# A change to a kernel

A Trainium2 kernel in raw Bass. Each change is traced through the code before it is run; then its result is given, and at the end why.

## The inputs

From the reference program:

~~~python
D_MODEL = 1024
BATCH = 1
SEQ = 512
DEPTH = 1
CHUNK = 64
N_META = 16
Q_BLOCK = 128
HEAD_DIM = 64
N_HEADS_FOX = 8
N_HEADS_SB = 8
WIDTH_FOX = N_HEADS_FOX * HEAD_DIM
WIDTH_SB = N_HEADS_SB * HEAD_DIM
D_FF = 2816
CONV_WIDTH = 3
EPS = 1e-6
SPLIT_SIZES = (WIDTH_FOX, WIDTH_FOX, WIDTH_FOX, N_HEADS_FOX,
               WIDTH_SB, WIDTH_SB, WIDTH_SB, D_MODEL, D_MODEL)
PROJ_WIDTH = sum(SPLIT_SIZES)
SPLIT_POINTS = tuple(sum(SPLIT_SIZES[:i + 1]) for i in range(len(SPLIT_SIZES) - 1))
GRID_W = 64
ATTN_HEADS = 8
ATTN_KV_HEADS = 2
ATTN_HEAD_DIM = 64
ATTN_WIDTH = ATTN_HEADS * ATTN_HEAD_DIM
KV_WIDTH = ATTN_KV_HEADS * ATTN_HEAD_DIM
ROPE_THETA = 10000.0
MLSTM_HEADS = 4
MLSTM_HEAD_DIM = 128
MLSTM_WIDTH = MLSTM_HEADS * MLSTM_HEAD_DIM
MLSTM_CHUNK = 64
CONV_WIDTH_2 = 5
N_GATES = 4 * MLSTM_HEADS
FORGET_BIAS_LO = 3.0
FORGET_BIAS_HI = 6.0
MIX_WIDTH = ATTN_WIDTH + MLSTM_WIDTH
IN_PROJ_WIDTH = ATTN_WIDTH + 2 * KV_WIDTH + 4 * MLSTM_WIDTH + N_GATES
def setup_inputs(seed=0):
    out = dict(first_inputs(seed))
    for name, value in second_inputs(seed + 1).items():
        if name != "x":
            out[name + "_2"] = value
    return out
def setup_inputs(seed=0):
    import zlib
    import numpy as np
    out = dict(_drawn_inputs(seed))
    spreads = {}
    factors = {'conv_b': 3.401,
     'b_ada_2': 2.848,
     'norm_mix_g_2': 8.0,
     'q_norm_g_2': 8.0,
     'k_norm_g_2': 8.0,
     'conv_b_2': 200.0,
     'mlstm_norm_g_2': 32.52,
     'norm_ffn_g_2': 6.052,
     'final_norm_g_2': 22.935}
    for name, (base, spread) in spreads.items():
        noise = np.random.default_rng([zlib.crc32(name.encode()), seed]).standard_normal(out[name].shape)
        drawn = base * np.exp(spread * noise) if base else spread * noise
        out[name] = jnp.asarray(drawn.astype(out[name].dtype))
    for name, factor in factors.items():
        out[name] = (out[name] * factor).astype(out[name].dtype)
    return out
~~~

## The kernel

This version passes the check below. Parts that the changes do not touch are left out, as marked.

~~~python
from contextlib import ExitStack
import numpy as np
import concourse.bass as bass
from concourse import mybir
F = mybir.dt.float32
R = mybir.dt.float32r
ALU = mybir.AluOpType
ACT = mybir.ActivationFunctionType
AX = mybir.AxisListType
P = 128
T1 = 528
Q0 = 12
TQ = T1 - Q0
T2 = 512
CH = 2048
# ... lines 16 to 34 left out
NCON = _at
# ... lines 36 to 127 left out
NORM_N = (T1, TQ, TQ, T2, T2, T2, T2)
DIRECT = ((), (7,), (6, 7), (7,), (4, 5, 6, 7), (), (6, 7))
SUM0 = [sum(max(7 - len(d), 0) for d in DIRECT[:i]) for i in range(8)]
# ... lines 131 to 176 left out
def build(nc, W, XT, VECS, CONS, ROPE, OUT):
    with ExitStack() as ctx:
        S = {n: ctx.enter_context(nc.semaphore(n)) for n in SEMS + DMA_SEMS}
# ... lines 180 to 188 left out
        con = sb(ctx, [P, NCON])
# ... lines 190 to 196 left out
        rcol = sb(ctx, [P, 8])
# ... lines 198 to 204 left out
        rst = sb(ctx, [P, T1])
        sq = [sb(ctx, [P, T1]) for _ in range(2)]
# ... lines 207 to 284 left out
        sig = sb(b2, [P, 4, T2])
# ... lines 286 to 295 left out
        srow = sig[0:2, 0, :]
# ... lines 297 to 301 left out
        cv = [rst[:, 0:T2 + 4], tmp[1][:, 0:T2 + 4]]
        r_sq = [sq[0][:, 0:T2], sq[1][:, 0:T2], sig[:, 1, :]]
        r_rs = [tmp[i][:, 0:T2] for i in range(2)]
        hm = [sq[i][:, 0:T2] for i in range(2)]
# ... lines 306 to 333 left out
        gc = rst[:, 0:T2]
        fcol, frow = vec[:, VEC["g0"] + 4:VEC["g0"] + 6], tmp[1][0:2, 0:256]
        gp = [sq[i][:, 0:T2] for i in range(2)]
        wfh, wfl = whi[:, :, :].rearrange("p a n -> p (a n)"), wlo[:, :, :].rearrange("p a n -> p (a n)")
        dmod = gm1[:, 0:4]
        G, Gt, Gu = sq[0][:, 0:T2], sq[1][:, 0:T2], tmp[0][:, 0:T2]
        cf, cu, cs = sq[0][0:8, :], sq[1][0:8, :], tmp[0][0:8, :]
# ... lines 341 to 343 left out
        def bank(b, n, rows=slice(0, P), off=0):
            return psf[rows, 512 * b + off:512 * b + off + n]
# ... lines 346 to 356 left out
        def C(name, rows=P):
            a, b = CON[name]
            return con[0:rows, a:b]
# ... lines 360 to 367 left out
        def norm_acc(i):
            return (tmp[1] if i in (2, 4) else rst)[:, 0:NORM_N[i]]
# ... lines 370 to 377 left out
        def _(sp_):
# ... lines 379 to 404 left out
            sp_.dma_start(con[:, :], CONS).then_inc(S["d_con"], 16)
# ... lines 406 to 430 left out
        @block.gpsimd
        def _(po):
# ... lines 433 to 439 stand in the diff
            rstd(2, 5)
            po.wait_ge(S["ev_dn_a"], 4)
# ... lines 442 to 444 left out
            for n in range(5):
                c = rcq[:, 8 * n:8 * n + 8]
                po.wait_ge(S["r_eps"], n + 1)
                po.tensor_tensor(c, c, half[:, 0:8], ALU.pow).then_inc(S["r_pow"], 1)
            for hd in range(4):
                po.wait_ge(S["tl_q"], hd + 1)
                po.tensor_tensor(scol[:, 0:4], scol[:, 0:4], half[:, 0:4], ALU.pow).then_inc(S["tl_pow"], 1)
# ... lines 452 to 454 left out
        def _(pe):
# ... lines 456 to 460 left out
            def three(out, wh, wl, xh, xl, first, last):
                pe.matmul(out, wh, xh, start=first, stop=False)
                pe.matmul(out, wh, xl, start=False, stop=False)
                return pe.matmul(out, wl, xh, start=False, stop=last)
            def tile(w, i, m, kt, xh, xl, c0, parts, b, xl_need=None):
                for q, n in enumerate(parts):
                    a = c0 + sum(parts[:q])
# ... lines 468 to 474 left out
            def wide_tiles(w, xh, xl, c0, parts, bs, xl_base, done):
                for k in range(8):
                    if xl_base is not None:
                        pe.wait_ge(S["xl"], xl_base + k + 1)
                    for i, b in enumerate(bs):
                        for q, n in enumerate(parts):
                            a = c0 + sum(parts[:q])
# ... lines 482 to 495 left out
            def col_stat(src, n, b, first, rhs, off=0):
                for j, (a, _) in enumerate(col_tiles(n)):
                    ins = pe.matmul(bank(b, 1, off=off + j), src[:, a:a + 128], rhs, start=(first and j == 0), stop=True,
                                    skip_group_check=True)
                return ins
            def col_spread(b, n, col):
                for j, (a, w) in enumerate(col_tiles(n)):
                    ins = pe.matmul(bank(b, w, off=128 * j), col[:, j:j + 1].to_broadcast([P, P]),
                                    C("id")[:, 128 - w:128], start=(j % 4 == 0), stop=True, skip_group_check=True)
                return ins
            def norm_sums(i, b, off=0):
                n = NORM_N[i]
                pe.wait_ge(S["sum"], SUM0[i + 1])
                col_stat(norm_acc(i), n, b, True, C("o1024")[:, 0:1], off).then_inc(S["col"], 1)
            def norm_sum_of(i, b, k, off=0):
# ... lines 511 to 530 stand in the diff
                                    C("id")[:, 128 - m:128], start=True, stop=True, skip_group_check=True)
                return ins
            H2 = (264, 264)
# ... lines 534 to 557 left out
            norm_sums(0, 7, 264)
            tile(w, 0, 128, 8, xuh, xul, 264, H2[1:], 5).then_inc(S["mm_qk"], 1)
            pe.wait_ge(S["pow"], 1)
            spread_aside(T1).then_inc(S["spr"], 1)
# ... lines 562 to 581 left out
            def fox_scores(n):
# ... lines 583 to 599 left out
                else:
                    p, t = divmod(n - 2, 4)
                    L = 128 * t + 128
# ... lines 603 to 606 left out
                    for x in range(2):
                        pe.matmul(bank(4 + x, L), selr[:, 2 * p + x:2 * p + x + 1].to_broadcast([P, P]), ct[:, 0:L],
# ... lines 609 to 612 left out
            def fox_turn(n, x):
# ... lines 614 to 620 left out
                if n < 2 and x == 1:
                    ins = pe.transpose(bank(6, P, slice(0, 16)), b[:, 1, 0:16], C("id"))
                else:
                    for j in range(4 if n < 2 else (n - 2) % 4 + 1):
                        ins = pe.transpose(bank(6, P, off=128 * j), b[:, x, 128 * j:128 * j + 128], C("id"))
# ... lines 626 to 681 left out
            HQ = (TQ // 2, TQ // 2)
            def sb_scores(n):
# ... lines 684 to 702 left out
                else:
                    p, t = divmod(n - 2, 4)
                    L = 128 * t + 128
# ... lines 706 to 713 left out
            def sb_turn(n, x):
# ... lines 715 to 722 left out
                if n < 2 and x == 1:
                    ins = pe.transpose(bank(6, P, slice(0, 16)), b[:, 1, 0:16], C("id"))
                else:
                    for j in range(4 if n < 2 else (n - 2) % 4 + 1):
                        ins = pe.transpose(bank(6, P, off=128 * j), b[:, x, 128 * j:128 * j + 128], C("id"))
# ... lines 728 to 754 left out
            def ada_sums(g, b, col):
                pe.wait_ge(S["a_acc"], 8 * (g + 1))
                for j in range(4):
                    ins = pe.matmul(bank(b, 1, off=col + j), acc_of(g)[:, 128 * j:128 * j + 128], C("one")[:, 0:1],
# ... lines 759 to 824 left out
                    pe.wait_ge(S["ev_wo_a"] if j % 2 else S["ev_wo_d"], j // 2)
                    tile(w, i, 128, 8, mh, ml, 0, HQ, 2 * (j % 2)).then_inc(S["mm_wout"], 1)
            def up1():
# ... lines 828 to 838 stand in the diff
                    x = w if z < 2 else up1()
                    for q in range(2):
                        cols, a = slice(128 * (z % 2), 128 * (z % 2) + 128), q * HQ[0]
# ... lines 842 to 845 left out
                if k == 6:
                    norm_sums(2, 7, 264)
            w = up1()
            norm_sum_of(2, 7, 6, 264)
            norm_sum_of(2, 7, 7, 264)
            for q in range(2):
                for k in range(8):
                    ins = three(bank(6 + q, HQ[q]), w[0][:, k, 128:256], w[1][:, k, 128:256],
# ... lines 854 to 860 stand in the diff
                for i in range(2):
                    j = 2 * c + i
                    pe.wait_ge(S["up_c"], j - 3)
# ... lines 864 to 907 left out
                    ins = pe.matmul(bank(5, 256, slice(0, 2), off=256 * z), shr[:, k, :], w[1][:, k, :], start=False,
                                    stop=(k == 7), skip_group_check=True)
                ins.then_inc(S["mm_q2"], 1)
# ... lines 911 to 921 stand in the diff
                pe.wait_ge(S["xl"], 25 + k)
                for b, c in ((1, 0), (2, 128)):
                    ins = three(bank(b, T2), w[0][:, k, c:c + 128], w[1][:, k, c:c + 128], xmh[:, k, :], xml[:, k, :],
# ... lines 925 to 929 left out
                if k == 4:
                    norm_sums(4, 7)
                if k >= 5:
                    norm_sum_of(4, 7, k - 1)
            ins.then_inc(S["mm_q2"], 1)
            norm_sum_of(4, 7, 7)
            w2 = weights(AT["kq", 0], 8)
            shift_rows(1, w2)
            norm_spread(4, 7)
            pe.wait_ge(S["ev_q2"], 1)
            for j in range(4):
                ins = pe.matmul(bank(6, 1, off=j), srow[:, 128 * j:128 * j + 128], C("one", 2), start=(j == 0), stop=True,
                                skip_group_check=True)
            ins.then_inc(S["mm_q2"], 1)
            def rope_norm(n):
# ... lines 945 to 947 left out
                for t in range(4):
                    ins = pe.matmul(bank(6, 2, off=8 * n + 2 * t), r_sq[n % 3][:, 128 * t:128 * t + 128], C("hsel"),
                                    start=(t == 0), stop=True, skip_group_check=True)
                ins.then_inc(S["r_col"], 1)
            def rope_turn(n):
# ... lines 953 to 955 left out
                pe.matmul(bank(7, T2), C("perm"), qk2[:, QT[n], :], start=True, stop=True).then_inc(S["r_pm"], 1)
# ... lines 957 to 984 left out
            def gqa_turn(u, x):
# ... lines 986 to 993 left out
                for j in range(4):
                    ins = pe.transpose(bank(6, P, off=128 * j), gqb[u % 2][:, x, 128 * j:128 * j + 128], C("id"))
# ... lines 996 to 1012 left out
            def beside_attention(f, part):
                nonlocal w
                if part == 0:
# ... lines 1016 to 1021 left out
                    elif f <= 6:
                        pe.wait_ge(S["ev_o2"], f - 2)
# ... lines 1024 to 1048 left out
            def gate_columns():
                pe.wait_ge(S["cv_c"], 3)
                for d in range(2):
                    pe.wait_ge(S["row_t"], 4 * d + 4)
                    for i in range(4):
                        for c0, rw in ((0, rowt[3 * d]), (32, rowt[3 * d + 2])):
                            ins = pe.transpose(bank(1, 4, off=c0 + 16 * d + 4 * i), rw[:, 128 * i:128 * i + 128],
                                               C("id", 4)[:, 0:4])
                ins.then_inc(S["mm_gt"], 1)
            def prep(hd, piece):
# ... lines 1059 to 1072 left out
                else:
# ... lines 1074 to 1081 left out
                    pe.matmul(bank(5 if hd == 0 and d == 1 else 2, T2), selr[:, hd:hd + 1].to_broadcast([P, P]),
# ... lines 1083 to 1205 left out
            for k in range(8):
# ... lines 1207 to 1220 left out
                if k == 1:
                    pe.wait_ge(S["tl_y"], 4)
                    norm_sums(5, 7)
                if k == 4:
                    norm_spread(5, 7)
            for c in range(1, FAST):
# ... lines 1227 to 1237 left out
                if c == 1:
                    pe.wait_ge(S["ev_w2b"], 8)
                    for k in range(8):
# ... lines 1241 to 1245 left out
                        if k == 1:
                            pe.wait_ge(S["cst"], 14)
                            for i in range(2):
                                ins = pe.matmul(bank(4, 1, off=i), frow[:, 128 * i:128 * i + 128], C("one", 2),
# ... lines 1250 to 1291 left out
            def turn_out(ks, ts):
                for t in ts:
                    for k in ks:
                        ins = pe.transpose(bank(2 * t + k // 4, 128, off=128 * (k % 4)), xg[:, k, 128 * t:128 * t + 128],
                                           C("id"))
                ins.then_inc(S["spr"], 1)
# ... lines 1298 to 1302 left out
            norm_sums(6, 3, 384)
            norm_sum_of(6, 3, 6, 384)
            norm_sum_of(6, 3, 7, 384)
# ... lines 1306 to 1309 left out
            pe.wait_ge(S["eps"], 7)
# ... lines 1311 to 1314 left out
        def _(ac):
# ... lines 1316 to 1329 left out
            def square(i, k, src, split_src=False):
                n, d = NORM_N[i], DIRECT[i]
                if len(d) == 8:
                    if k >= 2:
                        ac.wait_ge(S["col"], COL0[i] + k - 1)
                elif k == 0:
                    ac.activation(norm_acc(i), src, ACT.Square).then_inc(S["sq"], 1)
                    return
                elif k >= 3 and k - 2 in d:
                    ac.wait_ge(S["col"], COL0[i] + 2 + d.index(k - 2))
                elif k >= 3:
                    ac.wait_ge(S["sum"], SUM0[i] + k - 2)
                out = sq[k % 2][:, 0:n]
                ac.activation(halves(out) if split_src else out, src, ACT.Square).then_inc(S["sq"], 1)
            def eps(i, b, off=0):
                a, z = CON["eps"]
                nc_ = (NORM_N[i] + 127) // 128
                ac.wait_ge(S["col"], COL0[i + 1])
# ... lines 1348 to 1355 stand in the diff
            def spread_aside(i):
                n = NORM_N[i]
                ac.wait_ge(S["spr"], i + 1)
                ac.activation(rst[:, 0:512].rearrange("p (b n) -> p b n", b=4), ps[:, 0:4, 264:392], ACT.Copy)
                ac.activation(rst[:, 512:n], bank(3, n - 512, off=392), ACT.Copy).then_inc(S["rst"], 1)
            def apply_norm(a, n, shift, xh, k0=0, k1=8):
                for k in range(k0, k1):
# ... lines 1363 to 1365 left out
                    else:
                        ac.activation(xh[:, k, 0:n], tmp[k % 2][:, 0:n], ACT.Identity, bias=shift(k)).then_inc(S["xh"], 1)
            for k in range(8):
                ac.dma_start(h[:, k, :], XT[k]).then_inc(S[f"d_h{k}"], 16)
            for k in range(8):
# ... lines 1371 to 1377 left out
                ac.activation(xuh[:, k, :], h[:, k, :], ACT.Copy, scale=V("g0", k)).then_inc(S["xh"], 1)
# ... lines 1379 to 1384 left out
            eps(0, 7, 264)
            spread_aside(0)
            ac.activation(ct[:, :], con[:, 0:T1], ACT.Copy, scale=0.0).then_inc(S["cst"], 1)
            ac.activation(idr[:, :], C("id"), ACT.Copy).then_inc(S["cst"], 1)
# ... lines 1389 to 1392 left out
            ac.activation(mr_s[:, :], C("b_s"), ACT.Copy).then_inc(S["cst"], 1)
            ac.activation(mr_tos[:, :], C("b_tos"), ACT.Copy).then_inc(S["cst"], 1)
            ac.activation(mr_s32[:, :], C("b_s32"), ACT.Copy).then_inc(S["cst"], 1)
            ac.activation(mr_l32[:, :], C("b_l32"), ACT.Copy).then_inc(S["cst"], 1)
            ac.activation(selr[:, :], C("sel2"), ACT.Copy).then_inc(S["cst"], 1)
            ac.activation(sel4[:, :].rearrange("p (a n) -> p a n", a=8), C("sel2").unsqueeze(2).to_broadcast([P, 8, 32]),
# ... lines 1399 to 1401 left out
            def evac_qk(g):
# ... lines 1403 to 1405 left out
                ac.activation(halves(qkb[:, g - 8, :]), pair(2, 264), ACT.Copy, scale=0.125 if g < 12 else 1.0
                              ).then_inc(S["ev_qk_a"], 1)
            def evac_v(c, t):
                if t % 2 == 0:
                    return
                dst, col, m = (va, 256 * c, min(P, T1 - 128 * t)) if c < 2 else (vb, 256 * (c - 2), min(P, T1 - 128 * t))
                ac.wait_ge(S["mm_v"], 5 * c + t + 1)
                ac.activation(dst[0:m, t, col:col + 256], bank(t % 4, 256, slice(0, m)), ACT.Copy
                              ).then_inc(S["ev_v_a"], 1)
            split(AT["f", 0] + 1)
            ac.wait_ge(S["sum"], 7)
            ac.wait_ge(S["mm_f"], 1)
            ac.activation(halves(cf), ps[0:8, 4:6, 0:264], ACT.Identity, bias=V("bf")[0:8, :]).then_inc(S["f_a"], 1)
# ... lines 1419 to 1423 left out
            ac.activation(cs, cs, ACT.Exp, scale=-1.0).then_inc(S["f_a"], 1)
            ac.wait_ge(S["f_a"], 3)
            ac.activation(cu, cs, ACT.Ln, bias=1.0).then_inc(S["f_a"], 1)
# ... lines 1427 to 1433 left out
            def fox_exp(n):
# ... lines 1435 to 1438 left out
                if n < 2:
                    ac.activation(b[:, :, :].rearrange("p a n -> p (a n)")[:, 0:T1], bank(4, T1), ACT.Exp,
                                  bias=fxmn[:, n:n + 1], scale=-1.0, accum_out=fxrs[:, n:n + 1]).then_inc(S["fx_ex"], 1)
                else:
                    L = 128 * ((n - 2) % 4) + 128
                    for x in range(2):
                        c = 2 * n + x
                        ac.activation(b[:, x, 0:L], bank(4 + x, L), ACT.Exp, bias=fxmn[:, c:c + 1], scale=-1.0,
                                      accum_out=fxrs[:, c:c + 1]).then_inc(S["fx_ex"], 1)
            def fox_turned(n):
                L = 512 if n < 2 else 128 * ((n - 2) % 4) + 128
# ... lines 1450 to 1453 left out
            def fox_normalise(n):
                L, c = (512, n) if n < 2 else (128 * ((n - 2) % 4) + 128, 2 * n)
                ac.wait_ge(S["fx_ri"], n + 1)
                ac.activation(fxb[n % 2][:, 0, 0:L], fxb[n % 2][:, 0, 0:L], ACT.Copy, scale=fxri[:, c:c + 1]
# ... lines 1458 to 1486 left out
            def sb_sigmoids(n):
                if n < 2:
                    src, dst = bank(2 + 2 * n, T1), [b[n][:, :, :].rearrange("p a n -> p (a n)")[:, 0:T1] for b in (kp, kq)]
                else:
                    L = 128 * ((n - 2) % 4) + 128
                    src, dst = pair(2 + 2 * (n % 2), L), [b[n % 2][:, :, 0:L] for b in (kp, kq)]
# ... lines 1493 to 1497 left out
                ac.activation(dst[1], src, ACT.Sigmoid, scale=-1.0).then_inc(S["k_sg"], 1)
                ac.activation(dst[0], src, ACT.Sigmoid).then_inc(S["k_sg"], 1)
            def sb_turned(n):
                L = 512 if n < 2 else 128 * ((n - 2) % 4) + 128
# ... lines 1502 to 1517 left out
            def fill_b(f):
                kind, n = FILL_B[f]
                if kind == "gate":
# ... lines 1521 to 1523 left out
                    ac.activation(halves(gt[n % 4][:, :]), pair(0 if f < 20 else (2, 4, 6)[(f - 20) % 3], TQ // 2),
# ... lines 1525 to 1552 left out
            for c in range(4):
                split(AT["wout", c] + 1)
                for i in range(2):
                    j = 2 * c + i
                    if j == 7:
# ... lines 1558 to 1560 left out
                        square(1, j, pair(2, TQ // 2), True)
                    if j % 2:
                        ac.wait_ge(S["mm_wout"], j + 1)
                        ac.activation(halves(mo[:, j, 0:TQ]), pair(2, TQ // 2), ACT.Copy).then_inc(S["ev_wo_a"], 1)
                        ac.wait_ge(S["ev_wo_a"], (j + 1) // 2)
                    else:
                        ac.wait_ge(S["ev_wo_d"], j // 2 + 1)
# ... lines 1568 to 1573 stand in the diff
                ac.activation(x2h[:, k, :], h[:, k, Q0:T1], ACT.Copy, scale=V("g2", k)).then_inc(S["xh"], 1)
                square(2, k, h[:, k, Q0:T1])
            split(AT["up", 2])
            eps(2, 7, 264)
            spread_aside(2)
            def narrow(d, v, ah, src, made):
# ... lines 1580 to 1584 left out
                ac.activation(ah[v % 4][:, :], src[:, v % 22, :], ACT.Copy).then_inc(S["an_hi"], 1)
# ... lines 1586 to 1595 left out
            for c in range(22):
# ... lines 1597 to 1611 left out
                if c == 21:
                    for b in range(4, 8):
                        ac.wait_ge(S["mm_dn"], dn_count(0, 1, 10, b - 4))
                        square(3, b, bank(b, T2))
                        if b % 2:
# ... lines 1617 to 1622 stand in the diff
                square(4, k, X(k))
                if k == 3:
                    split_part(AT["kq", 0], 1)
            eps(4, 7)
            ac.wait_ge(S["mm_q2"], 5)
            ac.activation(srow, bank(5, T2, slice(0, 2)), ACT.Copy).then_inc(S["ev_q2"], 1)
            spread(4, 7)
            ac.wait_ge(S["mm_q2"], 6)
            ac.activation(bcol[:, :], bank(6, 4), ACT.Copy).then_inc(S["ev_q2"], 1)
            def evac_q(n):
# ... lines 1633 to 1640 left out
                ac.activation(qk2[:, QT[n], :], qk2[:, QT[n], :], ACT.Identity, bias=bcol[:, c:c + 1]).then_inc(S["ev_q2"], 1)
# ... lines 1642 to 1646 left out
            def rope_eps(n):
                a, z = CON["eps"]
                ac.wait_ge(S["r_col"], n + 1)
                ac.activation(rcq[:, 8 * n:8 * n + 8], bank(6, 8, off=8 * n), ACT.Identity, bias=con[:, a:z]
# ... lines 1651 to 1656 left out
            def gqa_exp(u):
                p, t = divmod(u, 4)
                ac.wait_ge(S["gq_mx"], 2 * u + 2)
                for x in range(2):
# ... lines 1661 to 1663 left out
                    ac.activation(gqb[u % 2][:, x, :], bank(score_banks(u) + x, T2), ACT.Exp, bias=gqmn[:, c:c + 1],
                                  scale=rcq[:, r:r + 1], accum_out=gqrs[:, c:c + 1]).then_inc(S["gq_ex"], 1)
# ... lines 1666 to 1670 left out
            def gqa_normalise(u):
                ac.wait_ge(S["gq_ri"], u + 1)
                ac.activation(gqb[u % 2][:, 0, :], gqb[u % 2][:, 0, :], ACT.Copy, scale=gqri[:, 2 * u:2 * u + 1]
                              ).then_inc(S["gq_na"], 1)
            def beside_attention(f):
                if f == 0:
# ... lines 1677 to 1679 left out
                    ac.activation(G, bank(0, T2), ACT.Identity, bias=V("gb")).then_inc(S["gt_a"], 1)
                    ac.wait_ge(S["gt_a"], 1)
                    ac.activation(Gt, G, ACT.Abs).then_inc(S["gt_a"], 1)
                    ac.wait_ge(S["gt_a"], 2)
                    ac.activation(Gt, Gt, ACT.Exp, scale=-1.0).then_inc(S["gt_a"], 1)
                    ac.wait_ge(S["gt_a"], 3)
# ... lines 1686 to 1692 stand in the diff
                        ac.wait_ge(S["cv_u"], 5 * j - 5)
                    else:
                        ac.wait_ge(S["cv_z"], 2)
# ... lines 1696 to 1703 left out
            def prep(hd, piece):
                if piece < 4:
# ... lines 1706 to 1710 left out
                    ac.activation(S_[hd % 2][:, piece, :], bank(0 if hd else (4, 5, 3, 4)[piece], T2), ACT.Copy,
                                  scale=P ** -0.5).then_inc(S["ev_s"], 1)
                else:
# ... lines 1714 to 1718 left out
                    ac.activation(mb[e % 3][:, :], bank(5 if e == 1 else 2, T2), ACT.Copy, scale=-1.0
# ... lines 1720 to 1745 left out
            for u in range(17):
# ... lines 1747 to 1754 left out
                if u == 2:
                    for d in range(2):
                        ac.activation(mrow[d][:, :], con[:, 0:T2], ACT.Copy, scale=0.0).then_inc(S["mr_hi"], 1)
# ... lines 1758 to 1770 left out
                if u == 8:
                    ac.wait_ge(S["gt_d"], 6)
                    ac.wait_ge(S["mr_lo"], 2)
                    ac.activation(ncol[:, :].rearrange("p (d h i) -> p d i h", d=2, h=4),
                                  bank(1, 32, off=32).rearrange("p (d i h) -> p d i h", d=2, h=4), ACT.Exp, scale=-1.0
                                  ).then_inc(S["gt_a"], 5)
                if u == 14:
# ... lines 1778 to 1783 stand in the diff
                    split(AT["wo2a", 0])
                if u == 16:
                    beside_attention(16)
            def weigh(u):
# ... lines 1788 to 1795 left out
                if r0 < r1:
                    c = 16 * d + 4 * i + hd
                    ac.activation(x[:, r0 - a0:r1 - a0], m[:, r0:r1], ACT.Exp, bias=gcol[:, c:c + 1])
                ac.wait_ge(S["ml_d"], u + 1)
                ac.activation(x[:, 128 * i - a0:128 * i - a0 + 128], dg[u % 2][:, :], ACT.Exp).then_inc(S["ml_e"], 1)
            def tail(hd, phase):
# ... lines 1802 to 1804 left out
                if phase == 1:
                    a, z = CON["eps"]
                    ac.wait_ge(S["tl_h"], 5 * hd + 4)
                    ac.activation(scol[:, 0:4], scol[:, 0:4], ACT.Identity, bias=con[:, a:z], scale=1 / 128
# ... lines 1809 to 1839 left out
            def input_high(j):
# ... lines 1841 to 1845 left out
                ac.activation(xfh[:, j, :], X(j), ACT.Copy, scale=gm2[:, j:j + 1]).then_inc(S["xh"], 1)
# ... lines 1847 to 1858 left out
            eps(5, 7)
            split(AT["gu2", 1])
            spread(5, 7)
            ac.wait_ge(S["mm_w2b"], 9)
            ac.activation(frow, bank(3, 256, slice(0, 2)), ACT.Copy).then_inc(S["cst"], 1)
            for k in range(8):
                s_ = modc[:, 24 + k:25 + k]
                ac.wait_ge(S["xs"], XS0[3] + k + 1)
                if k < 4:
                    ac.activation(b11h[:, k, :], z11[:, k, :], ACT.Identity, bias=s_)
                    ac.activation(b12h[:, k, :], z12[:, k, :], ACT.Identity, bias=s_).then_inc(S["xh"], 1)
                else:
                    ac.activation(b2xh[:, k - 4, :], z_[:, k, :], ACT.Identity, bias=s_).then_inc(S["xh"], 1)
# ... lines 1872 to 1874 left out
            def high(f, part):
# ... lines 1876 to 1878 left out
                src = (raw_[:, 0:1024], wsum[:, 0:2, :].rearrange("p a n -> p (a n)"), wsum[:, 2, :], raw_[:, 1024:CH])[part]
                last = 7 * f + bs[-1]
# ... lines 1881 to 1884 left out
                ac.wait_ge(S["mm_gu"], fast_done(0, last - 8) if last >= 8 else 2 * FAST - 2 if last < 4 else 2 * FAST)
                runs = [bs] if fast_place(f, bs[0]) + len(bs) <= 8 else [[b] for b in bs]
                for r in runs:
                    at, a = 512 * fast_place(f, r[0]), 512 * (r[0] - bs[0])
                    ins = ac.activation(wfh[:, at:at + 512 * len(r)], src[:, a:a + 512 * len(r)], ACT.Copy)
# ... lines 1890 to 1898 left out
            ac.activation(gs[0], gs[0], ACT.Silu, bias=fcol[:, 0:1]).then_inc(S["gu_s"], 1)
# ... lines 1900 to 1938 left out
            for c in range(22):
# ... lines 1940 to 1943 left out
                if c % 11 == 10:
                    for m in range(4):
# ... lines 1946 to 1948 left out
                        ac.activation(xg[:, b, :], X(b), ACT.Copy, scale=V("fg", b)).then_inc(S["xs"], 1)
            eps(6, 3, 384)
            ac.wait_ge(S["an_lo"], 88)
            ac.wait_ge(S["pow"], 7)
            for t in range(4):
                ac.wait_ge(S["spr"], TURNED[2 * t])
                ac.activation(aG[:, 2 * t, :], bank(2 * t, 512), ACT.Copy, scale=rcol[:, t:t + 1]).then_inc(S["ev_dn_a"], 1)
        @block.vector
        def _(dv):
# ... lines 1958 to 1965 left out
            def add(i, k):
                n = NORM_N[i]
                if k >= 2:
                    dv.wait_ge(S["sum"], SUM0[i] + k - 1)
                dv.wait_ge(S["sq"], 8 * i + k + 1)
                dv.tensor_tensor(norm_acc(i), norm_acc(i), sq[k % 2][:, 0:n], ALU.add).then_inc(S["sum"], 1)
# ... lines 1972 to 1975 left out
            def norm_tiles(a, norm, n, src, gain, shift, xh, xl, k0=0, k1=8):
# ... lines 1977 to 1985 left out
                dv.wait_ge(S["rst"], norm + 1)
# ... lines 1987 to 2020 left out
            def evac_v(c, t):
                if t % 2:
                    return
                dst, col, m = (va, 256 * c, min(P, T1 - 128 * t)) if c < 2 else (vb, 256 * (c - 2), min(P, T1 - 128 * t))
                dv.wait_ge(S["mm_v"], 5 * c + t + 1)
                dv.tensor_copy(dst[0:m, t, col:col + 256], bank(t % 4, 256, slice(0, m))).then_inc(S["ev_v_d"], 1)
            dv.wait_ge(S["rst"], 1)
# ... lines 2028 to 2059 left out
            def fox_normalise(n):
                c, k = (n, 1) if n < 2 else (2 * n, 2)
                L = 16 if n < 2 else 128 * ((n - 2) % 4) + 128
                dv.wait_ge(S["fx_ex"], fox_exps(n))
                dv.reciprocal(fxri[:, c:c + k], fxrs[:, c:c + k]).then_inc(S["fx_ri"], 1)
# ... lines 2065 to 2067 left out
            def fox_turned(n):
# ... lines 2069 to 2073 left out
                else:
                    L = 128 * ((n - 2) % 4) + 128
# ... lines 2076 to 2106 left out
            def sb_weights(n):
# ... lines 2108 to 2116 left out
                else:
                    L = 128 * ((n - 2) % 4) + 128
# ... lines 2119 to 2125 left out
            def sb_turned(n):
# ... lines 2127 to 2130 left out
                else:
                    L = 128 * ((n - 2) % 4) + 128
# ... lines 2133 to 2149 left out
            def modulation(c0, c1, b, col, done):
                dv.wait_ge(S["a_mv"], done)
                dv.tensor_tensor(modc[:, c0:c1], bank(b, c1 - c0, off=col), V("bada", c0, c1 - c0), ALU.add
                                 ).then_inc(S["mod"], 1)
            def fill_b(f):
                kind, n = FILL_B[f]
                if kind == "y":
                    k, g, src = n % 8, gt[n % 4], pair(0 if f < 20 else (2, 4, 6)[(f - 20) % 3], TQ // 2)
                    dv.wait_ge(S["ev_gate"], n + 1)
                    dv.wait_ge(S["mm_y"], n + 1)
                    if n < 8:
                        dv.tensor_tensor(halves(ma[:, k, :]), halves(g[:, :]), src, ALU.mult).then_inc(S["ev_y"], 1)
                    else:
                        dv.tensor_tensor(halves(g[:, :]), halves(g[:, :]), src, ALU.mult).then_inc(S["ev_y"], 1)
# ... lines 2164 to 2194 left out
            for c in range(4):
                split(AT["wout", c] + 1)
                for i in range(2):
                    j = 2 * c + i
                    if j % 2 == 0:
                        dv.wait_ge(S["mm_wout"], j + 1)
                        dv.tensor_copy(halves(mo[:, j, 0:TQ]), pair(0, TQ // 2)).then_inc(S["ev_wo_d"], 1)
# ... lines 2202 to 2205 left out
            dv.tensor_tensor(u1l, wraw[:, n % 2, 0:CH], u1h.bitcast(F), ALU.subtract).then_inc(S["w_lo"], 1)
            def x2_low(k):
                dv.wait_ge(S["xh"], 17 + k)
# ... lines 2209 to 2215 stand in the diff
                                        op0=ALU.mult, op1=ALU.mult).then_inc(S["rs_a"], 1)
                if k == 1:
# ... lines 2218 to 2228 left out
            def narrow(d, v, ah, al, src):
                dv.wait_ge(S["an_hi"], 44 * d + v + 1)
                dv.tensor_tensor(al[v % 4][:, :], src[:, v % 22, :], ah[v % 4][:, :].bitcast(F), ALU.subtract
                                 ).then_inc(S["an_lo"], 1)
            dv.wait_ge(S["rst"], 3)
            for j in range(44):
                i, part = j // 2, j % 2
                u, c, col = uu[part], uc[part], i + 22 * part
# ... lines 2237 to 2248 left out
                dv.tensor_tensor(halves(c[:, :]), pair(2 * (j % 4), TQ // 2), halves(rst[:, 0:TQ]), ALU.mult
# ... lines 2250 to 2253 left out
                dv.tensor_scalar(u[:, :], c[:, 4:TQ], V("cw", 3 * col + 2), V("cb", col), ALU.mult, ALU.add
                                 ).then_inc(S["up_u"], 1)
                dv.wait_ge(S["up_u"], 3 * j + 1)
                dv.scalar_tensor_tensor(out=u[:, :], in0=c[:, 3:TQ - 1], scalar=V("cw", 3 * col + 1), in1=u[:, :],
                                        op0=ALU.mult, op1=ALU.add).then_inc(S["up_u"], 1)
                dv.wait_ge(S["up_u"], 3 * j + 2)
                dv.scalar_tensor_tensor(out=u[:, :], in0=c[:, 2:TQ - 2], scalar=V("cw", 3 * col), in1=u[:, :],
# ... lines 2261 to 2293 left out
            def xm_low(k):
                dv.wait_ge(S["xh"], 25 + k)
# ... lines 2296 to 2302 stand in the diff
                                        op0=ALU.mult, op1=ALU.mult).then_inc(S["rs_a"], 1)
                if k == 1:
# ... lines 2305 to 2313 left out
            def evac_q(n):
                dv.wait_ge(S["mm_q2"], (4, 2, 3, 7)[n])
                dv.tensor_tensor(qk2[:, QT[n], :], bank(QB[n], T2), rst[:, 0:T2], ALU.mult).then_inc(S["r_x"], 1)
            def hn_tiles(k0, k1):
                norm_tiles(2, 4, T2, X, lambda k: gm1[:, k:k + 1], lambda k: modc[:, k:k + 1], hnh, hnl, k0, k1)
            dv.wait_ge(S["rst"], 5)
# ... lines 2320 to 2391 left out
            def gqa_normalise(u):
                dv.wait_ge(S["gq_ex"], 2 * u + 2)
                dv.reciprocal(gqri[:, 2 * u:2 * u + 2], gqrs[:, 2 * u:2 * u + 2]).then_inc(S["gq_ri"], 1)
# ... lines 2395 to 2417 left out
            for u in range(17):
# ... lines 2419 to 2431 left out
                    evac_v5(1, u - 14)
                if u < 15:
                    gqa_normalise(u + 1)
# ... lines 2435 to 2440 stand in the diff
                    dv.wait_ge(S["o_hi"], 7 + p)
                    dv.tensor_tensor(yal[:, p, :], bank(7, T2), yah[:, p, :].bitcast(F), ALU.subtract
                                     ).then_inc(S["o_lo"], 1)
                if u == 7:
                    for d in range(2):
                        dv.wait_ge(S["mr_hi"], 3 + d)
                        dv.tensor_tensor(mrow[d][32:36, :], rowt[3 * d + 1][:, :], mrow[d][0:4, :].bitcast(F), ALU.subtract
                                         ).then_inc(S["mr_lo"], 1)
# ... lines 2449 to 2460 stand in the diff
            dv.wait_ge(S["ev_v5_d"], 4)
            dv.memset(v2[:, :, 256:644:129], 1.0).then_inc(S["ev_v5_d"], 1)
            def weigh(u):
# ... lines 2464 to 2468 left out
                dv.scalar_tensor_tensor(out=dg[u % 2][:, :], in0=mb[(2 * hd + d) % 3][:, 128 * i:128 * i + 128],
                                        scalar=gcol[:, c:c + 1], in1=C("b_gt") if d == 0 else C("b_lt"), op0=ALU.add,
# ... lines 2471 to 2478 left out
            def divide(g):
# ... lines 2480 to 2490 left out
                dv.reciprocal(c, c).then_inc(S["tl_d"], 1)
                dv.wait_ge(S["tl_d"], 3 * g + 3)
                r = four(c).to_broadcast([P, 2, 2, 128])
# ... lines 2494 to 2504 left out
            def tail(hd, phase):
# ... lines 2506 to 2510 left out
                if phase == 3:
                    dv.wait_ge(S["tl_pow"], hd + 1)
                    dv.tensor_tensor(x.rearrange("p (j c) -> p j c", j=4), x.rearrange("p (j c) -> p j c", j=4),
                                     scol[:, 0:4].unsqueeze(2).to_broadcast([P, 4, 128]), ALU.mult).then_inc(S["tl_h"], 1)
                if phase == 5:
                    dv.wait_ge(S["tl_tr"], hd + 1)
                    dv.wait_ge(S["o2_s"], 8)
                    dv.scalar_tensor_tensor(out=rb[0][:, :], in0=bank(7, T2), scalar=V("mg", hd), in1=sig[:, hd, :],
# ... lines 2519 to 2586 left out
            dv.wait_ge(S["pow"], 6)
# ... lines 2588 to 2599 left out
            dv.wait_ge(S["rst"], 6)
            for k in range(8):
                dv.scalar_tensor_tensor(out=z_[:, k, :], in0=X(k), scalar=gm2[:, k:k + 1], in1=rst[:, 0:T2], op0=ALU.mult,
# ... lines 2603 to 2635 left out
            def low(f, part):
                bs = [b for b in range(7) if FAST_PART[b] == part]
                raw_ = wraw[:, (FAST0 + f) % 2, :]
                src = (raw_[:, 0:1024], wsum[:, 0:2, :].rearrange("p a n -> p (a n)"), wsum[:, 2, :], raw_[:, 1024:CH])[part]
# ... lines 2640 to 2663 left out
            for i in range(2):
                dv.tensor_tensor(gs[i], bank(1 + i, T2), rst[:, 0:T2], ALU.mult).then_inc(S["rs_a"], 1)
# ... lines 2666 to 2726 left out
            dv.wait_ge(S["pow"], 7)
            for t in range(4):
                dv.wait_ge(S["spr"], TURNED[2 * t + 1])
# ... lines 2730 to 2801 left out
def constants():
# ... lines 2803 to 2818 left out
    src = np.where(m % 32 < 16, m + 16, m - 16)
# ... lines 2820 to 2828 left out
def rope_tables():
    t = np.arange(512)
    inv = (np.float32(10000.0) ** (-np.arange(0, 32, 2, dtype=np.float32) / np.float32(32))).astype(np.float32)
    row, col = (t // 64).astype(np.float32), (t % 64).astype(np.float32)
# ... lines 2833 to 2855 left out
~~~

## The check

Each version is built for the chip and then run in the instruction-level simulator with its race detector on. The run must end, and the outputs must be finite and agree with the reference within bounds. A version can fail by a data race, a semaphore race, a deadlock, NaN or inf, wrong values, a read of memory that it has not written, or a refusal by the build. The simulator fills memory that was never written with NaN and refuses most reads of bytes that still belong to an earlier tile.

## Change 1, to the kernel above

~~~diff
--- before.py
+++ after.py
@@ -433,7 +433,7 @@
             def rstd(i, n):
                 po.wait_ge(S["eps"], i + 1)
                 po.tensor_tensor(rcol[:, 0:n], rcol[:, 0:n], half[:, 0:n], ALU.pow
-                                 ).then_inc(S["pow"], 2 if i in (2, 4) else 1)
+                                 ).then_inc(S["pow"], 1)
             po.memset(half[:, :], -0.5).then_inc(S["half"], 1)
             po.wait_ge(S["half"], 1)
             rstd(0, 5)
@@ -511,20 +511,9 @@
                 n = NORM_N[i]
                 pe.wait_ge(S["sq"], 8 * i + k + 1)
                 col_stat(sq[k % 2][:, 0:n], n, b, k == 0, C("o1024")[:, 0:1], off).then_inc(S["col"], 1)
-            def norm_total(i, b):
-                n, ones = NORM_N[i], C("o1024").to_broadcast([P, P])
-                for src, last in ((norm_acc(i), False), (sq[1][:, 0:n], True)):
-                    if last:
-                        pe.wait_ge(S["sq"], 8 * i + 8)
-                    else:
-                        pe.wait_ge(S["sum"], SUM0[i + 1])
-                    ins = pe.matmul(bank(b, 512), ones, src[:, 0:512], start=not last, stop=last)
-                    if n > 512:
-                        ins = pe.matmul(bank(b + 1, n - 512), ones, src[:, 512:n], start=not last, stop=last)
-                    ins.then_inc(S["col"], 1)
             def norm_spread(i, b):
                 pe.wait_ge(S["pow"], i + 1)
-                col_spread(b, NORM_N[i], rcol).then_inc(S["spr"], 2 if i == 4 else 1)
+                col_spread(b, NORM_N[i], rcol).then_inc(S["spr"], 1)
             def spread_aside(n):
                 for j, (a, m) in enumerate(col_tiles(n)):
                     ins = pe.matmul(bank(min(j, 3), m, off=264 if j < 4 else 392), rcol[:, j:j + 1].to_broadcast([P, P]),
@@ -828,11 +817,13 @@
                 pe.wait_ge(S["w_lo"], split_count(AT["up", 1]))
                 return (u1h.rearrange("p (k c) -> p k c", k=8), u1l.rearrange("p (k c) -> p k c", k=8))
             pe.wait_ge(S["ev_y"], 16)
-            norm_total(1, 4)
+            norm_sums(1, 4)
+            norm_sum_of(1, 4, 7)
+            norm_spread(1, 4)
             w = weights(AT["up", 0], 8)
             pe.wait_ge(S["ev_wo_a"], 4)
             pe.wait_ge(S["ev_wo_d"], 4)
-            pe.wait_ge(S["eps"], 2)
+            pe.wait_ge(S["rst"], 2)
             for k in range(8):
                 pe.wait_ge(S["xl"], 17 + k)
                 for z in range(3):
@@ -854,7 +845,7 @@
                                 x2h[:, k, q * HQ[0]:q * HQ[0] + HQ[q]], x2l[:, k, q * HQ[0]:q * HQ[0] + HQ[q]], k == 0, k == 7)
                 if q == 0:
                     pe.wait_ge(S["pow"], 3)
-                    spread_aside(TQ).then_inc(S["spr"], 2)
+                    spread_aside(TQ).then_inc(S["spr"], 1)
             ins.then_inc(S["mm_up"], 1)
             for c in range(2, 22):
                 w = weights(AT["up", c], 8)
@@ -911,11 +902,13 @@
             w = weights(AT["q2", 0], 8)
             pe.wait_ge(S["ev_dn_d"], 1)
             pe.wait_ge(S["mod"], 5)
-            norm_total(3, 0)
+            norm_sums(3, 0)
+            norm_sum_of(3, 0, 7)
+            norm_spread(3, 0)
             pe.wait_ge(S["cst"], 11)
             pe.wait_ge(S["ev_dn_a"], 3)
             shift_rows(0, w)
-            pe.wait_ge(S["eps"], 4)
+            pe.wait_ge(S["rst"], 4)
             pe.wait_ge(S["ev_dn_d"], 4)
             pe.wait_ge(S["ev_dn_a"], 4)
             for k in range(8):
@@ -1348,8 +1341,9 @@
                 ac.activation(rcol[:, 0:nc_], bank(b, nc_, off=off), ACT.Identity, bias=con[:, a:z]).then_inc(S["eps"], 1)
             def root(i, b):
                 a, z = CON["eps"]
+                nc_ = (NORM_N[i] + 127) // 128
                 ac.wait_ge(S["col"], COL0[i + 1])
-                ac.activation(rst[:, 0:NORM_N[i]], bank(b, NORM_N[i]), ACT.Sqrt, bias=con[:, a:z]).then_inc(S["eps"], 1)
+                ac.activation(rcol[:, 0:nc_], bank(b, nc_), ACT.Sqrt, bias=con[:, a:z]).then_inc(S["eps"], 1)
             def spread(i, b):
                 ac.wait_ge(S["spr"], i + 1)
                 ac.activation(rst[:, 0:NORM_N[i]], bank(b, NORM_N[i]), ACT.Copy).then_inc(S["rst"], 1)
@@ -1568,6 +1562,7 @@
                     if j < 7:
                         square(1, j, mo[:, j, 0:TQ])
             root(1, 4)
+            spread(1, 4)
             ac.activation(shr[:, :, 0], modc[:, 0:8], ACT.Copy).then_inc(S["cst"], 1)
             for k in range(8):
                 ac.wait_ge(S["rs_b"], k + 1)
@@ -1617,6 +1612,7 @@
                             ac.activation(mo[:, b, 0:T2], bank(b, T2), ACT.Copy).then_inc(S["ev_dn_a"], 1)
             split_part(AT["kq", 0], 0)
             root(3, 0)
+            spread(3, 0)
             for k in range(8):
                 ac.wait_ge(S["rs_b"], 8 + k + 1)
                 ac.activation(xmh[:, k, :], X(k), ACT.Copy, scale=gm1[:, k:k + 1]).then_inc(S["xh"], 1)
@@ -1686,7 +1682,7 @@
                     ac.activation(Gu, Gt, ACT.Ln, bias=1.0).then_inc(S["gt_a"], 1)
                 elif f <= 4:
                     ac.wait_ge(S["mm_o2"], f)
-                    ac.activation(sig[:, f - 1, :], bank(f % 2, T2), ACT.Exp, scale=-1.0).then_inc(S["ev_o2"], 1)
+                    ac.activation(sig[:, f - 1, :], bank(f % 2, T2), ACT.Copy).then_inc(S["ev_o2"], 1)
                 elif f <= 12:
                     j = f - 5
                     if j >= 2:
@@ -1778,6 +1774,9 @@
                     conv_silu((0, 4, 1, 5))
                 if u == 15:
                     conv_silu((2, 6, 3, 7))
+                    for k in range(4):
+                        ac.wait_ge(S["ev_o2"], k + 1)
+                        ac.activation(sig[:, k, :], sig[:, k, :], ACT.Tanh, scale=0.5).then_inc(S["o2_s"], 1)
                     ac.preload_act_table_set(EXPLN)
                     prep(0, 0)
                     prep(0, 1)
@@ -2209,7 +2208,7 @@
                 dv.scalar_tensor_tensor(out=x2l[:, k, :], in0=h[:, k, Q0:T1], scalar=V("g2", k),
                                         in1=x2h[:, k, :].bitcast(F), op0=ALU.mult, op1=ALU.subtract).then_inc(S["xl"], 1)
             dv.wait_ge(S["eps"], 2)
-            dv.reciprocal(rst[:, 0:TQ], rst[:, 0:TQ]).then_inc(S["rst"], 1)
+            dv.reciprocal(rcol[:, 0:5], rcol[:, 0:5]).then_inc(S["pow"], 1)
             dv.wait_ge(S["rst"], 2)
             for k in range(8):
                 dv.scalar_tensor_tensor(out=mo[:, k, :], in0=mo[:, k, :], scalar=V("g1", k), in1=rst[:, 0:TQ],
@@ -2296,7 +2295,7 @@
                 dv.scalar_tensor_tensor(out=xml[:, k, :], in0=X(k), scalar=gm1[:, k:k + 1], in1=xmh[:, k, :].bitcast(F),
                                         op0=ALU.mult, op1=ALU.subtract).then_inc(S["xl"], 1)
             dv.wait_ge(S["eps"], 4)
-            dv.reciprocal(rst[:, 0:T2], rst[:, 0:T2]).then_inc(S["rst"], 1)
+            dv.reciprocal(rcol[:, 0:4], rcol[:, 0:4]).then_inc(S["pow"], 1)
             dv.wait_ge(S["rst"], 4)
             for k in range(8):
                 dv.scalar_tensor_tensor(out=mo[:, k, 0:T2], in0=mo[:, k, 0:T2], scalar=V("g3", k), in1=rst[:, 0:T2],
@@ -2435,6 +2434,9 @@
                 if u < 16:
                     gqa_turned(u)
                 if u == 16:
+                    for k in range(4):
+                        dv.wait_ge(S["o2_s"], k + 1)
+                        dv.tensor_scalar(sig[:, k, :], sig[:, k, :], 0.5, 0.5, ALU.mult, ALU.add).then_inc(S["o2_s"], 1)
                     split(AT["wo2a", 0])
                 if u >= 4 and u % 4 == 0:
                     p = u // 4 - 1
@@ -2449,12 +2451,6 @@
                 if u == 8:
                     dv.wait_ge(S["mm_gt"], 2)
                     dv.tensor_copy(gcol[:, :], bank(1, 32)).then_inc(S["gt_d"], 6)
-                if 3 <= u <= 6:
-                    e = sig[:, u - 3, :]
-                    dv.wait_ge(S["ev_o2"], u - 2)
-                    dv.tensor_scalar(e, e, 1.0, None, ALU.add).then_inc(S["o2_s"], 1)
-                    dv.wait_ge(S["o2_s"], 2 * u - 5)
-                    dv.reciprocal(e, e).then_inc(S["o2_s"], 1)
             dv.wait_ge(S["gt_d"], 6)
             dv.wait_ge(S["mm_v5"], 16)
             dv.wait_ge(S["ev_v5_a"], 4)
~~~

### Trace

1. The diff, hunk by hunk.
- `rstd`: `pow` rises by 1 for every norm, not by 2 for norms 2 and 4.
- PE: `norm_total` is removed; `norm_spread` raises `spr` by 1.
- PE norm 1: `norm_sums`, `norm_sum_of`, `norm_spread` in banks 4 and 5; the later wait is `rst` 2 instead of `eps` 2.
- PE `spread_aside(TQ)`: `spr` +1 instead of +2.
- PE norm 3: the same trio in bank 0; the later wait is `rst` 4.
- ACT `root`: Sqrt into `rcol`, 5 or 4 columns.
- ACT: `spread(1, 4)` and `spread(3, 0)` are added.
- ACT `sig`: Exp becomes Copy; four Tanh at u == 15, each raising `o2_s`.
- DVE: reciprocals of `rcol` raise `pow`; four `tensor_scalar` at u == 16 raise `o2_s`; the add and reciprocal pair at u 3 to 6 is removed.

2. Do the counters of the norms still line up? `pow`: Pool `rstd(0,5)` gives 1, the DVE reciprocal 2, `rstd(2,5)` 3, DVE 4, norm 4 gives 5. The earlier 1, 3, 5 met the same later waits. `spr`: 1, then `norm_spread(1, 4)` 2, `spread_aside(TQ)` 3, `norm_spread(3, 0)` 4, norm 4 gives 5, norm 5 gives 6; before it was 1, 3, 5, 6. `rst` 2 and 4 now come from `spread`. `eps` is unchanged. `col` rose twice in `norm_total`, and rises twice now (`norm_sums`, `norm_sum_of`). All totals agree.

3. `pow` now has two incrementing engines. Can Pool's third increment meet `pow` 2? Pool waits `po.wait_ge(S["eps"], i + 1)`, here 3. ACT reaches `eps(2, ...)` only after `spread(1, 4)`, which waits `spr` 2, which PE raises after its own `pow` 2 wait. Norms 3 and 4 form the same chain. These increments are ordered.

4. Accumulation, norm 1, n = 516. `norm_sums(1, 4)` writes one column per tile, j = 0 to 4, with `start` at j = 0 only. On the Trainium skill's PSUM page, a first matmul clears the bits of the whole bank over the quadrants written, so columns 1 to 4 overwrite. `norm_sum_of(1, 4, 7)` passes `k == 0` as False, so it adds `sq[1]` to all five. SUM0 counts 6 additions, tiles 0 to 6 in `rst`; tile 7 comes from `sq[1]` after `sq` 16. The mean is complete.

5. Spread of 516: j = 0 to 3 fill bank 4 at offsets 0, 128, 256, 384; j = 4 goes to offset 512, which is bank 5, with `start=(j % 4 == 0)`. If the last tile begins at 388, as the slice `C("id")[:,128-w:128]` implies, w = 4 selects positions 512 to 515. No matmul crosses a bank. ACT then reads `bank(4, 516)`, the two-bank range `norm_total` had filled.

6. Does the spread overwrite bank 4 while ACT still reads the sums? ACT `root` raises `eps` after its read, DVE waits `eps` 2 and raises `pow` 2, and PE waits that. After ACT's `spread`, PE waits `rst` 2 before the up tiles. Bank 0 of norm 3 is held the same way by `pow` 4 and `rst` 4.

7. `rst` is both `norm_acc(1)` and the target of `spread`. PE's read of the accumulator precedes `spr` 2, which ACT awaits. `rcol` is read by PE before `spr` 2, and ACT's next write of it follows that wait. Both are covered.

8. Can the new PE block deadlock? For norm 1, PE had no matmuls between `norm_total` and the `eps` wait, so blocking at `pow` 2 withholds no work. For norm 3, `shift_rows(0, w)` now comes after `pow` 4. ACT runs `split_part(AT["kq", 0], 0)` before `root(3, 0)`; its waits are left out. `w` is still read in the k loop after `shift_rows`, and PE formerly waited `eps` 4 before that loop, so that slot's release could not have been awaited there. The printed waits on `mm_q2` begin at 2. No cycle shows.

9. The arithmetic of `sig`: 0.5·tanh(x/2) + 0.5 is the sigmoid, as 1/(1+exp(-x)) was. ACT waits `ev_o2` k+1 before its in-place Tanh. The consumer in `tail` waits `o2_s` 8, and 4 + 4 = 8 needs every increment. The removed waits `ev_o2` and `o2_s` belong only to the removed pair. Values and total hold.

10. Do the four DVE waits each name the right Tanh? The lines are `dv.wait_ge(S["o2_s"], k + 1)` and then a `tensor_scalar` with `.then_inc(S["o2_s"], 1)`; ACT's Tanh raises the same `o2_s`. Trip k = 0: `o2_s` can reach 1 only by ACT's first Tanh. Trip k = 1 wants 2: ACT's Tanh 0 plus DVE's own trip 0 make 2 without Tanh 1. Trip k = 2 wants 3: Tanh 0 plus DVE trips 0 and 1 suffice. Trip k = 3 is the same with 4.

11. Does another line order all four Tanhs before DVE's u == 16? ACT issues them at u == 15, after `conv_silu((2, 6, 3, 7))`. DVE's printed earlier actions are `gqa_turned(15)`, `gqa_normalise(u + 1)` only while u < 15, and `evac_v5(1, 2)`. `gqa_normalise` waits `gq_ex`; the exponents of unit 15 are needed at DVE's u == 14. The `o_hi` wait at u == 16 stands after the new block. The heads of the u loops on ACT and DVE (1747 to 1754 and 2419 to 2431) are left out and may hold an order; none is printed.

12. The consequence: `o2_s` 2 has two unordered sources, ACT's second Tanh and DVE's own first `tensor_scalar`. If DVE runs ahead, it reads `sig[:, 1, :]` while Tanh writes it, or gets the raw copy. The overview page of the Trainium skill has engines running in parallel, synchronised only through semaphores. ACT may well be ahead in the run, but the wait itself does not prove it.

13. Remaining operands: Tanh and Copy run SBUF or PSUM to SBUF on ACT; the DVE reciprocal and `tensor_scalar` are on SBUF. All are legal, and no space grows.

14. Weighing: the norm rewiring is consistent in counts, banks and order. The one fault on the page is the shared `o2_s`, whose waits for k = 1 to 3 can be met by the waiter's own increments. A detector would most likely name it a semaphore race first, with a data race on `sig` as its alternative. It would pass only if an unprinted wait orders ACT's Tanhs ahead of DVE's u == 16, which is possible.

Verdict before the run: it fails with a semaphore race (chance of passing: 40 in 100).

### Result

The version failed with a semaphore race.

~~~text
SemaphoreRace: DVE (I-16542) waits for semaphore $206 o2_s >= 2, which can be met by Activation (I-13350) (incremented it to 2) and also by DVE (I-16540) (incremented it to 5): on hardware the wait may pass after either.
~~~

## Trying a fix

Step 10 found this fault: its trip k = 1 is the wait `o2_s >= 2` of I-16542. ACT's second Tanh, I-13350, made 2; I-16540 is DVE's own first `tensor_scalar`, which made 5 after four Tanhs. One wait for 4 before the loop counts ACT's increments only.

~~~diff
--- before.py
+++ after.py
@@ -2435,6 +2435,6 @@
                     gqa_turned(u)
                 if u == 16:
+                    dv.wait_ge(S["o2_s"], 4)
                     for k in range(4):
-                        dv.wait_ge(S["o2_s"], k + 1)
                         dv.tensor_scalar(sig[:, k, :], sig[:, k, :], 0.5, 0.5, ALU.mult, ALU.add).then_inc(S["o2_s"], 1)
                     split(AT["wo2a", 0])
~~~

All four DVE increments now follow the wait for 4, so only the four Tanhs can meet it, and the total of 8 for `tail` stands. The value 5 in the message shows that ACT had finished its Tanhs before DVE's first increment, so a new deadlock is unlikely. The risk left is a fault hidden so far, in a left-out reader of `sig` or in the wrong values that a later comparison would show. Chance of passing: 86 in 100.

The patched version passed the check.

The run confirms that one wait for 4 ends the report and that the outputs agree with the reference; the patched version was not run on a chip. The patch cures the fault. It gives up an overlap: DVE's trip 0 could follow Tanh 0 and now stands behind Tanh 3. The rewired norms passed only together with the rest, so no hunk of theirs is proven alone.

## Why change 1 failed

The deciding rule is that an increment which a wait did not count, but which can stand in for one that it counted, must be ordered after the wait or after the increments that it counted. The message bears it out for two engines. Before the change each semaphore had one source here: ACT alone raised `ev_o2`, and DVE alone raised `o2_s`.

A chip could be harmed: the message says the wait may pass after either, and the Trainium skill's overview has engines running in parallel, synchronised only through semaphores. With DVE ahead, trip 1 would scale a raw copy or a half-written row (not run).

The trace in hindsight. Step 10 decided the case by counting the k = 1 wait both ways. Step 12's remark that ACT "may well be ahead in the run" agrees with the count in the message. Step 11 rested on the left-out heads of the two u loops; the report shows that whatever stands there did not satisfy the checker. The patched version keeps the rewired norms, so the doubts weighed in steps 2 to 8 did not fail its check. The data race on `sig` named in step 14 is the same hole, and the single wait closes it.

To carry over. When a change lets an engine wait in a loop on a semaphore that its own loop body also raises, count for each trip whether its own earlier increments can stand in for the producer's; here, one wait for the producer's full count ahead of the loop leaves only one source.
